# A change to a kernel

A Trainium2 kernel in raw Bass. Each change is traced through the code before it is run; then its result is given, and at the end why.

## The inputs

From the reference program:

~~~python
D_MODEL = 1024
BATCH = 1
SEQ = 512
DEPTH = 2
CHUNK = 64
Q_BLOCK = 128
A_WIDTH = D_MODEL // 2
A_HEADS = 4
A_DK = A_WIDTH // A_HEADS
A_DV = A_WIDTH // A_HEADS
B_WIDTH = D_MODEL - A_WIDTH
B_HEADS = 4
B_HEAD_DIM = B_WIDTH // (2 * B_HEADS)
EVEN_IN = 4 * A_WIDTH + 3 * B_WIDTH
C_HEADS = 16
C_HEAD_DIM = D_MODEL // C_HEADS
ODD_IN = 4 * D_MODEL + C_HEADS
D_FF = -(-8 * D_MODEL // (3 * 256)) * 256
N_EVEN = (DEPTH + 1) // 2
N_ODD = DEPTH // 2
ALPHA = (2 * DEPTH) ** 0.25
BETA = (8 * DEPTH) ** -0.25
MASK_VALUE = -1e30
kernel_name = "hybrid_hgrn2_diffattn_fox_deepnorm"
F32 = jnp.float32
_drawn_inputs = setup_inputs
def setup_inputs(seed: int = 0) -> dict:
    key = jax.random.key(seed)
    ks = jax.random.split(key, 21)
    nrm = lambda k, shape, s: jax.random.normal(k, shape, F32) * s
    d_in = D_MODEL ** -0.5
    return {
        "x": nrm(ks[0], (BATCH, SEQ, D_MODEL), 1.0),
        "even_w_in": nrm(ks[1], (N_EVEN, D_MODEL, EVEN_IN), d_in),
        "even_w_out": nrm(ks[2], (N_EVEN, D_MODEL, D_MODEL), d_in * BETA),
        "hgrn_lb_logits": nrm(ks[3], (N_EVEN, A_WIDTH), 0.1),
        "diff_lq1": nrm(ks[4], (N_EVEN, B_HEAD_DIM), 0.1),
        "diff_lk1": nrm(ks[5], (N_EVEN, B_HEAD_DIM), 0.1),
        "diff_lq2": nrm(ks[6], (N_EVEN, B_HEAD_DIM), 0.1),
        "diff_lk2": nrm(ks[7], (N_EVEN, B_HEAD_DIM), 0.1),
        "hgrn_norm_g": 1.0 + nrm(ks[8], (N_EVEN, A_DV), 0.02),
        "diff_norm_g": 1.0 + nrm(ks[9], (N_EVEN, 2 * B_HEAD_DIM), 0.02),
        "fox_w_in": nrm(ks[10], (N_ODD, D_MODEL, ODD_IN), d_in),
        "fox_w_out": nrm(ks[11], (N_ODD, D_MODEL, D_MODEL), d_in * BETA),
        "fox_b_f": 2.0 + nrm(ks[12], (N_ODD, C_HEADS), 0.1),
        "fox_qnorm_g": 1.0 + nrm(ks[13], (N_ODD, C_HEAD_DIM), 0.02),
        "fox_knorm_g": 1.0 + nrm(ks[14], (N_ODD, C_HEAD_DIM), 0.02),
        "ffn_w1": nrm(ks[15], (DEPTH, D_MODEL, 2 * D_FF), d_in),
        "ffn_w2": nrm(ks[16], (DEPTH, D_FF, D_MODEL), D_FF ** -0.5 * BETA),
        "ln1_g": 1.0 + nrm(ks[17], (DEPTH, D_MODEL), 0.02),
        "ln1_b": nrm(ks[18], (DEPTH, D_MODEL), 0.02),
        "ln2_g": 1.0 + nrm(ks[19], (DEPTH, D_MODEL), 0.02),
        "ln2_b": nrm(ks[20], (DEPTH, D_MODEL), 0.02),
    }
def setup_inputs(seed=0):
    import zlib
    import numpy as np
    out = dict(_drawn_inputs(seed))
    spreads = {}
    factors = {'diff_lq1': 3.054,
     'diff_lk1': 8.0,
     'diff_lq2': 8.0,
     'diff_lk2': 3.491,
     'hgrn_norm_g': 8.0,
     'diff_norm_g': 8.0,
     'fox_b_f': 64.0,
     'fox_qnorm_g': 8.0,
     'fox_knorm_g': 8.0}
    for name, (base, spread) in spreads.items():
        noise = np.random.default_rng([zlib.crc32(name.encode()), seed]).standard_normal(out[name].shape)
        drawn = base * np.exp(spread * noise) if base else spread * noise
        out[name] = __import__('jax').numpy.asarray(drawn.astype(out[name].dtype))
    for name, factor in factors.items():
        out[name] = (out[name] * factor).astype(out[name].dtype)
    return out
~~~

## The kernel

This version passes the check below. Parts that the changes do not touch are left out, as marked.

~~~python
import math
from contextlib import ExitStack
import concourse.bass as bass
from concourse import mybir
F32 = mybir.dt.float32
F32R = mybir.dt.float32r
BF16 = mybir.dt.bfloat16
U16 = mybir.dt.uint16
ALU = mybir.AluOpType
ACT = mybir.ActivationFunctionType
AX_X = mybir.AxisListType.X
P = 128
D = 1024
TS = 512
NT = TS // P
KD = D // P
DEPTH = 2
AH = 4
FH = 16
HD = 64
CHUNK = 64
D_FF = 2816
NF = D_FF // P
ALPHA = (2 * DEPTH) ** 0.25
LAM_INIT = 0.8 - 0.6 * math.exp(-0.3 * 0)
LEVELS = [64, 32, 16, 8, 4, 2, 1]
SLOT = 2048
RAW = 2
RING = 3
PIECES = 4
FOX_LEAD = [("q", 0), ("k", 0), ("v", 0)]
FOX_PARTS = [[("q", 1), ("k", 1), ("v", 2)], [("q", 2), ("k", 2), ("v", 3)], [("q", 3), ("k", 3), ("g", 0)],
             [("g", 1), ("g", 2), ("g", 3)]]
FOX_ORDER = FOX_LEAD + [x for part in FOX_PARTS for x in part]
PAIRS = FH // 2
PART_UNITS = 2 * NT
TINY = 2.0 ** -64
LN_EXP = "natural_log_exp_and_others"
def weight_chunks(w):
    out = []
    def feature_major(stage, m, n0):
        out.append((stage, [(0, m[:, n0:n0 + 256].rearrange("(k p) n -> p k n", p=P), KD, 256)], KD * 256))
    def token_major(stage, m, n0, k0, nk, width=512):
        src = m[k0 * P:(k0 + nk) * P, n0:n0 + width].rearrange("(k p) n -> p k n", p=P)
        out.append((stage, [(0, src, nk, width)], nk * width))
    def columns(stage, m, n0):
        token_major(stage, m, n0, 0, 4)
        token_major(stage, m, n0, 4, 4)
    def tail(l, mixer_out):
        for half in range(2):
            columns(f"out{l}", mixer_out, half * 512)
        for j in range(NF):
            w1 = w["ffn_w1"][l].rearrange("(k p) n -> p k n", p=P)
            out.append((f"up{l}", [(0, w1[:, :, j * P:(j + 1) * P], KD, P),
                                   (KD * P, w1[:, :, D_FF + j * P:D_FF + (j + 1) * P], KD, P)], SLOT))
        for half in range(2):
            k0 = 0
            for nk in ([2, 4, 4, 4, 4, 4], [4, 4, 4, 4, 4, 2])[half]:
                token_major(f"down{l}", w["ffn_w2"][l], half * 512, k0, nk)
                k0 += nk
# ... lines 61 to 88 left out
def build(nc, w, out):
    chunks = weight_chunks(w)
    stage_chunks = {}
    for c, (stage, _, _) in enumerate(chunks):
        stage_chunks.setdefault(stage, []).append(c)
    with ExitStack() as ctx:
        top = [-(-nc.sbuf_base // 32) * 32]
        def at(name, shape, dt, offset):
            return nc.alloc_sbuf_tensor_at(name, shape, dt, offset=offset)
        def place(name, free, dt, size):
            t = at(name, [P, *free], dt, top[0])
            n = size
            for f in free:
                n *= f
            top[0] += -(-n // 32) * 32
            return t
# ... lines 105 to 109 left out
        xT_lo = place("xT_lo", [KD, TS], F32R, 4)
        w_raw = [place(f"w_raw{i}", [SLOT], F32, 4) for i in range(RAW)]
        w_hi = [place(f"w_hi{i}", [SLOT], F32R, 4) for i in range(RING)]
        w_lo = [place(f"w_lo{i}", [SLOT], F32R, 4) for i in range(RING)]
        ident = place("ident", [P], F32, 4)
        ident_bf = place("ident_bf", [P], BF16, 2)
# ... lines 116 to 123 left out
        def take(name, free, dt, at_el):
            t = at(name, [P, *free], dt, arena + 4 * at_el)
            n = 1
            for f in free:
                n *= f
            return t, at_el + n
# ... lines 130 to 177 left out
        banks = ctx.enter_context(nc.psum_tensor("banks", [P, 8, 512], F32))
        psum = [banks[:, b, :] for b in range(8)]
        def sem(name):
            return ctx.enter_context(nc.semaphore(name))
        w_loaded = [sem(f"w_loaded{i}") for i in range(RAW)]
        hi_ready, lo_ready, w_used = sem("hi_ready"), sem("lo_ready"), sem("w_used")
        consts_in, out_done = sem("consts_in"), sem("out_done")
        rows_in = [sem(f"norm{l}_rows_in") for l in range(DEPTH)]
# ... lines 186 to 190 left out
        act_step, dve_step = sem("act_step"), sem("dve_step")
        T_hi, T_lo = sem("T_hi"), sem("T_lo")
        S = {}
        def named(*names):
            for n in names:
                S[n] = sem(n)
        named("norm_done", "o_ready", "first_in", "first_hi", "first_lo", "oe_normed", "oe_z", "oe_hi", "oe_lo", "od_hi", "od_lo", "var_ready", "root_ready", "silu_done", "h_hi", "h_lo", "h_mul",
# ... lines 198 to 201 left out
              "fmax", "fexp", "fnorm", "fpT_a", "fpT_b", "c_split", "c_in", "o_gated", "o_hi", "o_lo")
        chunk_used = {}
        PAIR = {(t, t): t for t in range(NT)} | {(0, 1): 4, (2, 3): 5, (0, 2): 6, (0, 3): 7, (1, 2): 8, (1, 3): 9}
        uses, bank_count, last = {}, [0] * 8, [None] * 8
# ... lines 206 to 222 left out
        N_CONSTS = len(consts)
        block = ctx.enter_context(nc.Block())
        def chunk_at(stage, i=0):
            return stage_chunks[stage][i]
        def hi(c, a, n):
            return w_hi[c % RING][:, a:a + n]
        def lo(c, a, n):
            return w_lo[c % RING][:, a:a + n]
        units = []
        for h in range(0, AH, 2):
# ... lines 233 to 251 left out
        D_UNITS = AH * NT
        diff_pieces = [(c, p) for c in (stage_chunks["b_k"][1], *stage_chunks["a_g"]) for p in range(PIECES)]
        def pieces_at(s):
            return diff_pieces[s:s + 1]
        def gate_slot(h):
            return diff_pieces.index((stage_chunks["a_g"][h // 2], 2 * (h % 2) + 1))
        def gate_of(s, lag):
            for h in range(AH):
                if gate_slot(h) + lag == s:
                    return h
            return None
        def keys_at(s):
            for c, p in pieces_at(s) if s >= 0 else []:
                if chunks[c][0] == "b_k" and p % 2 == 1:
                    return groups_of(c)[p // 2]
            return None
        SPARE_BANK_UNIT = len(diff_pieces) - 3
        DIFF_ROUND = {1: stage_chunks["a_g"][1], 4: stage_chunks["out0"][0], 8: stage_chunks["out0"][1],
                      12: stage_chunks["out0"][2], D_UNITS + 2: stage_chunks["out0"][3]}
        def pieces_of(part):
            return [(c, p) for name, i in part for c in stage_chunks[f"fox{name}{i}"] for p in range(PIECES)]
        F_UNITS = PAIRS * NT
# ... lines 274 to 282 left out
        SCORE_BANKS = [(5, 6), (5, 7), (6, 7)]
        def heads_at(i):
            if not 0 <= i < len(fox_steps) or fox_steps[i][0] is None:
                return None
            c, p = fox_steps[i][0]
            stage = chunks[c][0]
            if stage[3] not in "qk":
                return None
            part, j = "qk".index(stage[3]), int(stage[4])
            return part, j, p, (2 * j + part) * NT + p
        def values_at(i):
            if not 0 <= i < len(fox_steps) or fox_steps[i][0] is None:
                return None
            c, p = fox_steps[i][0]
            stage = chunks[c][0]
            return (stage, p) if stage[3] == "v" and stage_chunks[stage][-1] == c else None
        def gate_at(i):
            if not 0 <= i < len(fox_steps) or fox_steps[i][0] is None:
                return None
            c, p = fox_steps[i][0]
            stage = chunks[c][0]
            return 2 * int(stage[4]) + p // 2 if stage[3] == "g" and p % 2 == 1 else None
        TURN_LAG = 4
        round_at = {}
        for i, (piece, _) in enumerate(fox_steps):
            if piece:
                c, p = piece
                if c == chunk_at("foxk0") and p % 2 == 0:
                    round_at[i] = c + 1 + p // 2
                elif c != chunk_at("foxk0") and p == (3 if chunks[c][0] == "foxv0" else 1):
                    round_at[i] = c + 2
        lo_behind = {}
        for i, c in round_at.items():
            at = i - 3 if c == chunk_at("foxv0") else i - 2
            end = 2 if c == chunk_at("foxv0") else 3
# ... lines 318 to 326 left out
        def nth(kinds, u):
            return sum(1 for k, _, _ in units[:u] if k in kinds)
        MM = ("diag", "level", "near", "far")
        def unit_of(kind, h, n=0):
            return units.index((kind, h, n))
        def groups_of(c):
            stage = chunks[c][0]
            i = stage_chunks[stage].index(c)
            if stage.startswith("foxg"):
                return [(stage, 0), (stage, 1)]
            if stage in ("a_f", "a_q", "a_g", "b_q", "b_k"):
                return [(stage, 2 * i), (stage, 2 * i + 1)]
            if i % 2 == 1:
                return [(stage, t) for t in range(NT)]
            return []
        def targets(ap, b):
            return ap.rearrange("p t (n two b) -> p t n two b", two=2, b=b)[:, :, :, 1, :]
        def segments(h, z):
            if z == 1:
                return fT[:, h, :].rearrange("p (n two) -> p n two", two=2)
            at_el = TS - 2 * TS // z
            return spans[:, h % 2, at_el:at_el + TS // z].rearrange("p (n two) -> p n two", two=2)
        def span_of(h, t):
            at_el = TS - 2 * TS // P + t
            return spans[:, h % 2, at_el:at_el + 1]
        def halves(ap, b):
            return ap.rearrange("p (n two b) -> p n two b", two=2, b=b)
        def silu_buf(j):
            return silu_g[:, j, :]
        def h_buf(j):
            return psum[4 + j % 2]
        @block.tensor
        def _(pe):
            mm = nc.tensor.matmul
            def open_bank(key, bank, reader):
                if last[bank]:
                    who, count = last[bank]
                    pe.wait_ge(freed[who][bank], count)
                read_count[reader][bank] += 1
                bank_count[bank] += 1
                last[bank] = (reader, read_count[reader][bank])
                uses[key] = (bank, bank_count[bank], reader)
                return psum[bank]
            def close_bank(key, ins):
                ins.then_inc(bank_full[uses[key][0]], 1)
            def used_with_bank(c, key):
                chunk_used[c] = (bank_full[uses[key][0]], uses[key][1])
            alone = [0]
            def used_alone(c, ins):
                ins.then_inc(w_used, 1)
                alone[0] += 1
                chunk_used[c] = (w_used, alone[0])
            gid = [0]
            gemm_banks = [4]
            def next_gemm_bank():
                gid[0] += 1
                return (gid[0] - 1) % gemm_banks[0]
            def products(acc, l_hi, l_lo, r_hi, r_lo, first, final):
                mm(acc, l_hi, r_lo, start=first, stop=False)
                mm(acc, l_lo, r_hi, start=False, stop=False)
                return mm(acc, l_hi, r_hi, start=False, stop=final)
            def weights_in(c):
                pe.wait_ge(hi_ready, c + 1)
                pe.wait_ge(lo_ready, c + 1)
            def feature_chunk(c, reader):
                stage, _, _ = chunks[c]
                weights_in(c)
                for j, key in enumerate(groups_of(c)):
# ... lines 395 to 405 left out
            def token_chunk(c, reader, src_hi, src_lo, k_base, first, final, width=512, places=None):
                stage, _, size = chunks[c]
                nk = size // width
                weights_in(c)
# ... lines 410 to 430 left out
            def columns(stage, reader, src_hi=xT_hi, src_lo=xT_lo, places=None):
                a, b = stage_chunks[stage]
                yield from token_chunk(a, reader, src_hi, src_lo, 0, True, False, places=places)
                yield from token_chunk(b, reader, src_hi, src_lo, 4, False, True)
            def drain(pieces):
                for _ in pieces:
                    pass
            def turn_tile(tag, t, src, ready, first_bank, rounds=(0, 1)):
                for r in rounds:
                    if r == rounds[0]:
                        ready()
                    key = (tag, t, r)
                    at_bank = first_bank[r] if isinstance(first_bank, tuple) else first_bank + r - rounds[0]
                    acc = open_bank(key, at_bank, "dve")
                    for j in range(4):
                        f = (4 * r + j) * P
                        ins = nc.tensor.transpose(acc[:, j * P:(j + 1) * P], src[:, t, f:f + P], ident[:, :])
                    close_bank(key, ins)
            def wait_tiles(n):
                pe.wait_ge(T_hi, 2 * n)
                pe.wait_ge(T_lo, 2 * n)
            pe.wait_ge(ident_in, 16)
            def turn_x(t):
                turn_tile("x", t, x_res, lambda: pe.wait_ge(x_in[t], 16), 2 * t)
# ... lines 455 to 457 left out
            def turn_normed(tag, step, t, bank):
                turn_tile(tag, t, x_res, lambda: pe.wait_ge(S["norm_done"], step * NT + t + 1), bank)
# ... lines 460 to 464 left out
                def turn(t):
                    turn_tile("o0", t, o_even, lambda: pe.wait_ge(S["o_ready"], t + 1), 2, (1,))
                def begin(t):
                    open_bank(("out0", 1, "acc", t), accs[t], "dve")
                    begun[t] = uses[("out0", 1, "acc", t)]
                    weights_in(c2)
                    tok = slice(t * P, (t + 1) * P)
                    for k in range(4):
                        ins = products(psum[accs[t]][:, :], o_hi_e[:, k, tok], o_lo_e[:, k, tok],
                                       hi(c2, k * 512, 512), lo(c2, k * 512, 512), k == 0, False)
                    if t == NT - 1:
                        used_alone(c2, ins)
                def first(t):
                    pe.wait_ge(S["od_hi"], t + 1)
                    pe.wait_ge(S["od_lo"], t + 1)
                    next(rest)
                src = [(c2, o_hi_e, o_lo_e, 0), (d2, xT_hi, xT_lo, 4)]
                def second(t):
                    acc_bank[t] = begun[t]
                    tail_tile(("out0", 1), t, src, (1,))
                def turn_norm(t, banks):
                    turn_normed("n1_0", 0, t, banks)
# ... lines 487 to 513 left out
                def second(t):
                    open_bank((f"out{l}", 1, "acc", t), (2, 3, 0, 1)[t], "dve")
                    acc_bank[t] = uses[(f"out{l}", 1, "acc", t)]
                    tail_tile((f"out{l}", 1), t, src, parts, True)
                def turn(t):
                    turn_normed(f"n1_{l}", 2 * l, t, turn_banks[t])
# ... lines 520 to 535 left out
            def fox_out():
                a, b, c2, d2 = stage_chunks["out1"]
                drain(first_out[1])
                rest = token_chunk(b, "dve", xT_hi, xT_lo, 4, False, ("out1", 0))
                def first(t):
                    pe.wait_ge(S["o_hi"], PAIRS - 1 + t + 1)
                    pe.wait_ge(S["o_lo"], PAIRS - 1 + t + 1)
                    next(rest)
                out_tiles(1, first, [(c2, o_hi4, o_lo4, 0), (d2, xT_hi, xT_lo, 4)], ((4, 5), (2, 3), (6, 7), (4, 5)))
            def tail_tile(name, t, parts, which, start=False):
# ... lines 546 to 548 left out
                for n in which:
                    c, src_hi, src_lo, k0 = parts[n]
                    if t == 0:
                        weights_in(c)
                    nk = chunks[c][2] // 512
                    for k in range(nk):
                        ins = products(acc, src_hi[:, k0 + k, tok], src_lo[:, k0 + k, tok],
# ... lines 556 to 570 left out
                def turn(t):
                    turn_normed("n2_0", 1, t, 4 + 2 * (t % 2))
# ... lines 573 to 604 left out
            def swiglu(l):
# ... lines 606 to 623 left out
                for i in range(6):
                    pe.wait_ge(S["h_lo"], l * NF + k0 + chunks[cs[i]][2] // 512)
                    drain(token_chunk(cs[i], "dve", hT_hi, hT_lo, k0, i == 0, (f"down{l}", 0) if i == 5 else False))
                    k0 += chunks[cs[i]][2] // 512
                k0 = 0
                for i in range(6, 9):
                    drain(token_chunk(cs[i], "dve", hT_hi, hT_lo, k0, i == 6, False))
                    k0 += chunks[cs[i]][2] // 512
                parts = []
                for i in range(9, 12):
                    parts.append((cs[i], hT_hi, hT_lo, k0))
                    k0 += chunks[cs[i]][2] // 512
                down_tiles(l, parts)
            running = {}
# ... lines 638 to 722 left out
            for kind, a, b in even_seq:
                if kind == "unit":
                    unit_products(a)
                    continue
                stage = chunks[a][0]
                if stage not in pieces:
                    if stage in ("a_i", "b_v"):
# ... lines 730 to 736 left out
            N = D_UNITS
# ... lines 738 to 741 left out
            def turn_gated(h):
                pe.wait_ge(S["oe_normed"], NT)
                acc = open_bank(("oe", h), uses[("a_g", h)][0], "dve")
                for t in range(NT):
                    ins = nc.tensor.transpose(acc[:, t * P:(t + 1) * P], o_even[:, t, h * P:(h + 1) * P], ident[:, :])
                close_bank(("oe", h), ins)
            def diff_values(u):
                h, i = u // NT, u % NT
                if u == 0:
                    pe.wait_ge(S["bv_done"], NT)
                pe.wait_ge(S["pT_done"], u + 1)
                acc = open_bank(("diff", u), uses[("a_g", 2)][0] if u == SPARE_BANK_UNIT else 3, "dve")
                for j in range(i + 1):
                    ins = mm(acc[:, 0:P], pT_diff[:, u % 2, j * P:(j + 1) * P], bv[:, j, h * P:(h + 1) * P],
                             start=j == 0, stop=j == i)
                close_bank(("diff", u), ins)
# ... lines 758 to 794 left out
            def turn_heads(part, j, t, n):
                pe.wait_ge(S["qn_done"], n + 1)
                key = ("heads", n)
                acc = open_bank(key, 3, "act")
                for i in range(2):
                    ins = nc.tensor.transpose(acc[:, i * P:(i + 1) * P], qn[:, n % 3, i * P:(i + 1) * P], ident[:, :])
                close_bank(key, ins)
# ... lines 802 to 822 left out
            def turn_pair(u):
                pe.wait_ge(S["fnorm"], u + 1)
                for m in range(2):
                    acc = open_bank(("fT", u, m), 3 + m, ("act", "dve")[m])
                    for j in range(u % NT + 1):
                        ins = nc.tensor.transpose(acc[:, j * P:(j + 1) * P], p_fox[:, u % 3, m, j * P:(j + 1) * P],
                                                  ident[:, :])
                    close_bank(("fT", u, m), ins)
# ... lines 831 to 848 left out
            for i, (piece, s) in enumerate(fox_steps):
                if piece and i >= 2:
                    stage = chunks[piece[0]][0]
                    if stage not in running:
                        if stage == "foxk0":
# ... lines 854 to 882 left out
        def _(sp):
            def load(c, which=slice(None)):
                if c >= RAW:
                    sp.wait_ge(lo_ready, c - RAW + 1)
                for off, src, a, b in chunks[c][1][which]:
                    dst = w_raw[c % RAW][:, off:off + a * b].rearrange("p (a b) -> p a b", a=a)
                    first = c == 0 and off == 0
                    sp.dma_start(dst, src).then_inc(S["first_in"] if first else w_loaded[c % RAW], 16)
            sp.dma_start(ident[:, :], w["c_ident"]).then_inc(ident_in, 16)
            x = w["x"][0].rearrange("(t p) d -> p t d", p=P)
# ... lines 893 to 901 left out
            def ffn_rows(l):
                sp.wait_ge(*chunk_used[stage_chunks[f"down{l}"][6]])
                for i, name in enumerate(("ln2_g", "ln2_b")):
                    sp.dma_start(rows_ffn[:, i, :], w[name][l:l + 1, :].to_broadcast([P, D])).then_inc(rows_in[l], 16)
            for c in range(2, len(chunks)):
                if c == stage_chunks["down0"][-1] + 1:
                    ffn_rows(0)
# ... lines 909 to 932 left out
        def _(pool):
            for c, (_, _, size) in enumerate(chunks):
                if c > 0:
                    pool.wait_ge(hi_ready, c + 1)
                if c >= RING:
                    pool.wait_ge(*chunk_used[c - RING])
                for a in range(0, size, 512):
                    n = min(512, size - a)
                    behind = lo_behind.get(c, [None] * 4)[a // 512]
                    if behind:
                        pool.wait_ge(S[behind[0]], behind[1])
                    if c == 0 and a == 0:
                        pool.wait_ge(S["first_hi"], 1)
                    if c == 0 and a == size // 2:
                        pool.wait_ge(hi_ready, 1)
                    ins = nc.gpsimd.tensor_tensor(w_lo[c % RING][:, a:a + n], w_raw[c % RAW][:, a:a + n],
                                                  w_hi[c % RING][:, a:a + n].bitcast(F32), ALU.subtract)
                    if c == 0 and a + n < size:
                        ins.then_inc(S["first_lo"], 1)
                ins.then_inc(lo_ready, 1)
        def reader_of(eng, counts):
            def full(key):
                bank, n, _ = uses[key]
                eng.wait_ge(bank_full[bank], n)
                return psum[bank]
            def chain(ins, s):
                ins.then_inc(s, 1)
                counts[id(s)] = counts.get(id(s), 0) + 1
                eng.wait_ge(s, counts[id(s)])
            return full, chain
        @block.scalar
        def _(act):
            counts = {}
            full, chain = reader_of(act, counts)
            step = lambda ins: chain(ins, act_step)
            release = lambda ins, key: chain(ins, freed["act"][uses[key][0]])
            fn = nc.scalar.activation
            rounded = [0]
            loaded = {0: 0, 1: 0}
            need = []
            for c, (_, loads, _) in enumerate(chunks):
                loaded[c % RAW] += 16 * (len(loads) if c else 1)
                need.append(loaded[c % RAW])
            def hi_upto(n):
                while rounded[0] < min(n, len(chunks)):
                    c = rounded[0]
                    act.wait_ge(w_loaded[c % RAW], need[c])
                    if c >= RING:
                        act.wait_ge(*chunk_used[c - RING])
                    size = chunks[c][2]
                    chain(fn(w_hi[c % RING][:, 0:size], w_raw[c % RAW][:, 0:size], ACT.Copy), hi_ready)
                    rounded[0] += 1
            def split_hi(tag, t, rounds=(0, 1)):
                for r in rounds:
                    acc = full((tag, t, r))
                    dst = xT_hi[:, 4 * r:4 * r + 4, t * P:(t + 1) * P]
                    src = acc[:, :].rearrange("p (k n) -> p k n", k=4)
                    if tag == "o0":
                        chain(fn(dst, src, ACT.Copy, scale=gains[:, 1:2]), S["od_hi"])
                    else:
                        chain(fn(dst, src, ACT.Copy), T_hi)
            def root(dst, src, arg_sem, n, done, scale=1.0, bias=0.0):
                act.wait_ge(arg_sem, n)
                step(fn(dst, src, ACT.Ln, scale=scale, bias=bias))
                chain(fn(dst, dst, ACT.Exp, scale=-0.5), done)
            def evac(key, dst, src_fn, func=ACT.Copy, scale=1.0):
                acc = full(key)
                release(fn(dst, src_fn(acc), func, scale=scale), key)
            whole = lambda acc: acc[:, :]
            half = SLOT // 2
            act.wait_ge(S["first_in"], 16)
            chain(fn(w_hi[0][:, 0:half], w_raw[0][:, 0:half], ACT.Copy), S["first_hi"])
            split_hi("x", 0)
            act.wait_ge(w_loaded[0], 16)
            chain(fn(w_hi[0][:, half:SLOT], w_raw[0][:, half:SLOT], ACT.Copy), hi_ready)
            rounded[0] = 1
            for t in range(1, NT):
                split_hi("x", t)
            hi_upto(3)
            act.wait_ge(S["lam_arg"], 1)
            chain(fn(small[:, 0:2], small[:, 0:2], ACT.Exp), S["lam_exp"])
            chain(fn(small[:, 16:20], small[:, 16:20], ACT.Exp), S["lam_exp"])
            def projected(stage, dst, func):
                for h in range(AH):
                    hi_upto(stage_chunks[stage][h // 2] + 3)
                    evac((stage, h), dst[:, h, :], whole, func)
            projected("a_f", kT, ACT.Sigmoid)
# ... lines 1020 to 1023 left out
            def unit_act(u):
                kind, h, n = units[u]
                if kind == "value":
                    acc = full(("value", h))
                    release(fn(o_even[:, :, h * P:(h + 1) * P], acc[:, :].rearrange("p (t n) -> p t n", t=NT),
                               ACT.Copy), ("value", h))
                    for t in range(NT):
                        chain(fn(junk[:, :], o_even[:, t, h * P:(h + 1) * P], ACT.Square,
                                 accum_out=stats[:, t, h:h + 1]), S["ms_done"] if t == NT - 1 else act_step)
            due = []
            for kind, a, b in even_seq:
# ... lines 1035 to 1037 left out
                for key in due:
                    dst = {"a_i": iv, "b_v": bv, "b_q": bqT, "b_k": bkT}[key[0]]
                    if key[0] == "b_v" and key[1] == 0:
                        act.wait_ge(S["lam_arg"], 1)
                    release(fn(dst[:, key[1], :], full(key), ACT.Copy, scale=HD ** -0.5 if key[0] == "b_q" else 1.0), key)
                    act.sem_inc(S[{"a_i": "i_done", "b_v": "bv_done", "b_q": "bq_done", "b_k": "bk_done"}[key[0]]], 1)
                due = []
                hi_upto(a + 2 if b < 2 else a + 3) if b == 1 or b == 3 else None
                g = groups_of(a)
                if len(g) == 2:
                    due = [g[0]] if b == 1 else [g[1]] if b == 3 else []
                elif g:
                    due = [g[b]]
            for key in due:
                evac(key, bqT[:, key[1], :], whole, ACT.Copy, HD ** -0.5)
                act.sem_inc(S["bq_done"], 1)
            N = D_UNITS
            root(stats[:, :, 8:12], stats[:, :, 0:4], S["ms_done"], AH, S["root_ready"], 1.0 / P, eps_ln[:, 1:2])
            nc.scalar.preload_act_table_set("exp_and_others")
            for s in range(N + 4):
                if 4 <= s < N + 4:
                    u = s - 4
                    acc = full(("diff", u))
                    chain(fn(junk[:, :], acc[:, 0:P], ACT.Square, scale=stats[:, u % NT, 13:14],
                             accum_out=stats[:, u % NT, u // NT:u // NT + 1]), S["ms_done"])
                key = keys_at(s - 1)
                if key:
                    evac(key, bkT[:, key[1], :], whole)
                    act.sem_inc(S["bk_done"], 1)
                h = gate_of(s, 2)
                if h is not None:
                    act.wait_ge(S["oe_z"], h + 1)
                    chain(fn(o_hi_e[:, h, :], a_gate[:, h, :], ACT.Copy), S["oe_hi"])
                if s < N:
                    i = s % NT
                    n = (i + 1) * P
                    if s == 0:
                        act.wait_ge(S["act_free"], 1)
                    if s >= 2:
                        act.wait_ge(S["mix_done"], s - 1)
                    if s >= 3:
                        bank, cnt, _ = uses[("pT", s - 3)]
                        act.wait_ge(bank_full[bank], cnt)
                    for m in range(2):
                        act.wait_ge(S["max_done"], s + 1)
                        key = ("score", s, m)
                        acc = full(key)
                        c = 24 + 4 * (s % 2) + m
                        ins = fn(p_map[:, s % 3, m, 0:n], acc[:, 0:n], ACT.Exp, bias=small[:, c:c + 1],
                                 accum_out=small[:, c + 2:c + 3])
                        release(ins, key)
                    act.sem_inc(S["exp_done"], 1)
                if 2 <= s < N + 2:
                    u = s - 2
                    n = (u % NT + 1) * P
                    acc = full(("pT", u))
                    if u >= 2:
                        bank, cnt, _ = uses[("diff", u - 2)]
                        act.wait_ge(bank_full[bank], cnt)
                    release(fn(pT_diff[:, u % 2, 0:n], acc[:, 0:n], ACT.Copy), ("pT", u))
                    act.sem_inc(S["pT_done"], 1)
                h = gate_of(s, 0)
                if h is not None:
                    chain(fn(a_gate[:, h, :], full(("a_g", h))[:, :], ACT.Tanh, scale=0.5), S["gate_done"])
                if s in DIFF_ROUND:
                    hi_upto(DIFF_ROUND[s] + 1)
                if s == N - 1:
                    nc.scalar.preload_act_table_set(LN_EXP)
            root(stats[:, :, 8:12], stats[:, :, 0:4], S["ms_done"], AH + D_UNITS, S["root_ready"], 1.0 / P,
                 eps_ln[:, 1:2])
            def mixer_tail(l):
                if l == 0:
                    even_tail()
                    return
                hi_upto(stage_chunks[f"out{l}"][3] + 1)
                tag, up = f"n1_{l}", stage_chunks[f"up{l}"][0]
                ln_root(2 * l, 0)
                ln_root(2 * l, 1)
                split_hi(tag, 0)
                split_hi(tag, 1)
                hi_upto(up + 1)
                ln_root(2 * l, 2)
                hi_upto(up + 2)
                ln_root(2 * l, 3)
                split_hi(tag, 2)
                split_hi(tag, 3)
                hi_upto(up + 3)
            def even_tail():
                up = stage_chunks["up0"][0]
                for t in range(3):
                    split_hi("o0", t, (1,))
                ln_root(0, 0)
                split_hi("o0", 3, (1,))
                ln_root(0, 1)
                split_hi("n1_0", 0)
                hi_upto(up + 1)
                split_hi("n1_0", 1)
                ln_root(0, 2)
                hi_upto(up + 2)
                split_hi("n1_0", 2)
                ln_root(0, 3)
                hi_upto(up + 3)
                split_hi("n1_0", 3)
            def ln_root(step_n, t):
                root(stats[:, t, 14:15], stats[:, t, 13:14], S["ln_arg"], step_n * NT + t + 1, S["ln_done"],
                     bias=eps_ln[:, 0:1])
            def norm_act(tag, step_n, after):
                nc.scalar.preload_act_table_set(LN_EXP)
                for t in range(NT):
                    if t == NT - 2 and tag != "n2_1":
                        hi_upto(after + 1)
                    ln_root(step_n, t)
                    if t >= 1 and tag != "n2_1":
                        split_hi(tag, t - 1)
                    if t == NT - 2:
                        hi_upto(after + 2)
                if tag != "n2_1":
                    split_hi(tag, NT - 1)
                hi_upto(after + 3)
            def swiglu_act(l):
                for j, c in enumerate(stage_chunks[f"up{l}"]):
                    hi_upto(c + 2)
                    acc = full((f"up{l}", j, 0))
                    release(fn(silu_buf(j), acc[:, :], ACT.Silu), (f"up{l}", j, 0))
                    act.sem_inc(S["silu_done"], 1)
                    hi_upto(c + 3)
                    if j >= 1:
                        act.wait_ge(S["h_mul"], l * NF + j)
                        chain(fn(hT_hi[:, j - 1, :], h_buf(j - 1), ACT.Copy), S["h_hi"])
                act.wait_ge(S["h_mul"], l * NF + NF)
                chain(fn(hT_hi[:, NF - 1, :], h_buf(NF - 1), ACT.Copy), S["h_hi"])
                cs = stage_chunks[f"down{l}"]
                hi_upto(cs[-1] + 1)
                norm_act(f"n2_{l}", 2 * l + 1, cs[-1] + 1)
            mixer_tail(0)
            swiglu_act(0)
            def out_hi(f, tok=slice(0, TS), n=0):
                act.wait_ge(S["o_gated"], f + n + 1)
                dst = o_hi4[:, f, tok] if f < 4 else xT_hi[:, f, tok]
                chain(fn(dst, oT[:, f, tok], ACT.Copy, scale=0.5), S["o_hi"])
            def prob_copy(u):
                n = (u % NT + 1) * P
                acc = full(("fT", u, 0))
                if u >= 2:
                    full(("fv", u - 2))
                release(fn(pT_fox[:, u % 2, 0, 0:n], acc[:, 0:n], ACT.Copy), ("fT", u, 0))
                act.sem_inc(S["fpT_a"], 1)
            def turned_heads(part, j, t, n):
                acc = full(("heads", n))
                dst = qk[:, j % 2, part, :, t * P:(t + 1) * P]
                src = acc[:, 0:256].rearrange("p (k n) -> p k n", k=2)
                release(fn(dst, src, ACT.Copy, scale=gains[:, 4 + part:5 + part]), ("heads", n))
                act.sem_inc(S["qk_done"], 1)
            for i, (piece, s) in enumerate(fox_steps):
                if i == 0:
                    continue
                if values_at(i - 1):
                    stage, t = values_at(i - 1)
                    m, width = int(stage[4]), 512 if stage == "foxv0" else 256
                    evac((stage, t), v_all[:, t, 256 * m:256 * m + width], lambda acc: acc[:, 0:width])
                    act.sem_inc(S["v_done"], 1)
                if heads_at(i - 1):
                    part, j, t, n = heads_at(i - 1)
                    key = (f"fox{'qk'[part]}{j}", t)
                    if n >= 2:
                        act.wait_ge(S["qn_done"], n - 1)
                    evac(key, q_raw[:, n % 2, :], lambda acc: acc[:, 0:256])
                    chain(fn(sq[:, n % 2, :], q_raw[:, n % 2, :], ACT.Square), S["sq_done"])
                if heads_at(i - TURN_LAG):
                    turned_heads(*heads_at(i - TURN_LAG))
                if i in round_at:
                    hi_upto(round_at[i] + 1)
                if heads_at(i - 1):
                    n = heads_at(i - 1)[3]
                    root(fox_ms[:, n % 2, 1, :], fox_ms[:, n % 2, 0, :], S["qsum"], n + 1, S["qroot"], 1.0 / HD,
                         eps_ln[:, 1:2])
                    if n == 4 * 2 * NT - 1:
                        nc.scalar.preload_act_table_set("exp_and_others")
                if i == 2 * NT:
                    act.wait_ge(S["f_arg"], 1)
                    step(fn(gate_T[0:FH, 1, :], gate_T[0:FH, 1, :], ACT.Exp))
                if i == 2 * NT + 1:
                    nc.scalar.preload_act_table_set("natural_log")
                    chain(fn(gate_T[0:FH, 1, :], gate_T[0:FH, 1, :], ACT.Ln, bias=gains[0:FH, 2:3]), S["f_ln"])
                    nc.scalar.preload_act_table_set(LN_EXP)
                if i == 2 * NT + 3:
                    act.wait_ge(S["c_split"], 1)
                    for k in range(3):
                        nc.scalar.dma_start(c_rows[HD + k * FH:HD + (k + 1) * FH, :], c_parts[0:FH, k, :]
                                            ).then_inc(S["c_in"], 16)
                f = gate_at(i - 1)
                if f is not None:
                    if f >= 2:
                        act.wait_ge(S["o_gated"], f - 1)
                    evac((f"foxg{f // 2}", f % 2), gT[:, f % 2, :], whole, ACT.Tanh, 0.5)
                    act.sem_inc(S["g_done"], 1)
                    if f == 2:
                        out_hi(0)
                    if 2 <= f <= 4:
                        out_hi(f - 1)
                    if f == PAIRS - 1:
                        out_hi(4)
                        out_hi(5)
                if s is not None and s < F_UNITS:
                    n = (s % NT + 1) * P
                    act.wait_ge(S["fmax"], s + 1)
                    if s >= 3:
                        full(("fT", s - 3, 1))
                    for m in range(2):
                        c = 2 * (s % 4) + m
                        key = ("fs", s, m)
                        ins = fn(p_fox[:, s % 3, m, 0:n], full(key)[:, 0:n], ACT.Exp, bias=small[:, 16 + c:17 + c],
                                 accum_out=small[:, 24 + c:25 + c])
                        release(ins, key)
                    act.sem_inc(S["fexp"], 1)
                if s is not None and 2 <= s < F_UNITS + 2:
                    prob_copy(s - 2)
                if s == F_UNITS - 1:
                    out_hi(PAIRS - 2)
                if s == F_UNITS - 2:
                    hi_upto(stage_chunks["out1"][2] + 1)
                if s == F_UNITS + 2:
                    hi_upto(stage_chunks["out1"][3] + 1)
                if s is not None and s >= F_UNITS - 1:
                    t = s - (F_UNITS - 1)
                    out_hi(PAIRS - 1, slice(t * P, (t + 1) * P), t)
            nc.scalar.preload_act_table_set(LN_EXP)
            mixer_tail(1)
            swiglu_act(1)
            o = out[0].rearrange("(t p) d -> p t d", p=P)
            act.wait_ge(S["norm_done"], 4 * NT + 1)
            nc.scalar.dma_start(o[:, NT - 1, D // 2:D], x_res[:, NT - 1, D // 2:D]).then_inc(out_done, 16)
        @block.vector
        def _(dve):
            counts = {}
            full, chain = reader_of(dve, counts)
            step = lambda ins: chain(ins, dve_step)
            release = lambda ins, key: chain(ins, freed["dve"][uses[key][0]])
            v = nc.vector
            tt, ts, stt = v.tensor_tensor, v.tensor_scalar, v.scalar_tensor_tensor
            split = [0]
            def split_lo(tag, t, rounds=(0, 1)):
                for r in rounds:
                    split[0] += 1
                    acc = full((tag, t, r))
                    dve.wait_ge(T_hi, split[0])
                    tok = slice(t * P, (t + 1) * P)
                    dst = xT_lo[:, 4 * r:4 * r + 4, tok]
                    high = xT_hi[:, 4 * r:4 * r + 4, tok].bitcast(F32)
                    src = acc[:, :].rearrange("p (k n) -> p k n", k=4)
                    release(tt(dst, src, high, ALU.subtract), (tag, t, r))
                    dve.sem_inc(T_lo, 1)
            def split_mixed(t):
                acc = full(("o0", t, 1))
                dve.wait_ge(S["od_hi"], t + 1)
                tok = slice(t * P, (t + 1) * P)
                ins = stt(xT_lo[:, 4:8, tok], acc[:, :].rearrange("p (k n) -> p k n", k=4), gains[:, 1:2],
                          xT_hi[:, 4:8, tok].bitcast(F32), ALU.mult, ALU.subtract)
                release(ins, ("o0", t, 1))
                dve.sem_inc(S["od_lo"], 1)
            def refine(r, var, tmp):
                step(tt(tmp, r, r, ALU.mult))
                step(tt(tmp, tmp, var, ALU.mult))
                step(ts(tmp, tmp, -0.5, 1.5, ALU.mult, ALU.add))
                step(tt(r, r, tmp, ALU.mult))
# ... lines 1303 to 1339 left out
            def multiplied(kind, h, n=0):
                bank, cnt, _ = uses[("unit", unit_of(kind, h, n))]
                dve.wait_ge(bank_full[bank], cnt)
            def widen(h, z):
                seg = segments(h, z)
                nb = TS // (2 * z)
                q, k = halves(qT[:, h, :], z)[:, :, 1, :], halves(kT[:, h, :], z)[:, :, 0, :]
                tt(q, q, seg[:, :, 0:1].to_broadcast([P, nb, z]), ALU.mult)
                tt(k, k, seg[:, :, 1:2].to_broadcast([P, nb, z]), ALU.mult)
                wide = segments(h, 2 * z).rearrange("p n two -> p (n two)")
                chain(tt(wide, seg[:, :, 0], seg[:, :, 1], ALU.mult), S["decayed"])
# ... lines 1351 to 1393 left out
            def head_roots(n):
                total, r, tmp = stats[:, :, 0:4], stats[:, :, 8:12], stats[:, :, 16:20]
                dve.wait_ge(S["root_ready"], n)
                step(stt(tmp, r, -0.5 / P, r, ALU.mult, ALU.mult))
                step(stt(tmp, total, P * 1e-6, tmp, ALU.add, ALU.mult))
                step(stt(r, tmp, 1.5, r, ALU.add, ALU.mult))
            def norm_heads(t, part, done):
                o = o_even[:, t, 512 * part:512 * (part + 1)].rearrange("p (h d) -> p h d", h=AH)
                chain(tt(o, o, stats[:, t, 8:12].unsqueeze(2).to_broadcast([P, AH, P]), ALU.mult), done)
            U = len(units)
# ... lines 1404 to 1409 left out
            N = D_UNITS
# ... lines 1411 to 1459 left out
            def add_left(key, t, half):
                xs = x_res[:, t, half * 512:(half + 1) * 512]
                release(stt(xs, xs, ALPHA, full(key)[:, :], ALU.mult, ALU.add), key)
                step(v.bn_stats(stats[:, t, 6 * half:6 * half + 6], xs))
# ... lines 1464 to 1536 left out
            def lo_h(l, j):
                dve.wait_ge(S["h_hi"], l * NF + j + 1)
                chain(tt(hT_lo[:, j, :], h_buf(j), hT_hi[:, j, :].bitcast(F32), ALU.subtract), S["h_lo"])
            mixer_tail(0)
            swiglu_dve(0)
            def square_sums(part, j, t, n):
                dve.wait_ge(S["sq_done"], n + 1)
                m = fox_ms[:, n % 2, :, :]
                chain(v.tensor_reduce(m[:, 0, :], sq[:, n % 2, :].rearrange("p (h d) -> p h d", h=4), AX_X, ALU.add),
                      S["qsum"])
            def fox_heads(part, j, t, n):
                m = fox_ms[:, n % 2, :, :]
                dve.wait_ge(S["qroot"], n + 1)
                total, r, tmp = m[:, 0, :], m[:, 1, :], m[:, 2, :]
                step(stt(tmp, r, -0.5 / HD, r, ALU.mult, ALU.mult))
                step(stt(tmp, total, HD * 1e-6, tmp, ALU.add, ALU.mult))
                step(stt(r, tmp, 1.5, r, ALU.add, ALU.mult))
                if n >= 3:
                    full(("heads", n - 3))
                chain(tt(qn[:, n % 3, :].rearrange("p (h d) -> p h d", h=4),
                         q_raw[:, n % 2, :].rearrange("p (h d) -> p h d", h=4),
                         m[:, 1, :].unsqueeze(2).to_broadcast([P, 4, HD]), ALU.mult), S["qn_done"])
            def out_gate(f, src, tok=slice(0, TS)):
                dve.wait_ge(S["g_done"], f + 1)
                return stt(oT[:, f, tok], gT[:, f % 2, tok], 1.0, src, ALU.add, ALU.mult)
            def out_lo(f, tok=slice(0, TS), n=0):
                dve.wait_ge(S["o_hi"], f + n + 1)
                high = o_hi4[:, f, tok] if f < 4 else xT_hi[:, f, tok]
                dst = o_lo4[:, f, tok] if f < 4 else xT_lo[:, f, tok]
                chain(stt(dst, oT[:, f, tok], 0.5, high.bitcast(F32), ALU.mult, ALU.subtract), S["o_lo"])
# ... lines 1567 to 1644 left out
_INS = ["x", "even_w_in", "even_w_out", "hgrn_lb_logits", "diff_lq1", "diff_lk1", "diff_lq2", "diff_lk2",
# ... lines 1646 to 1669 left out
def kernel(**inputs):
# ... lines 1671 to 1676 left out
    for name, a in [(n, inputs[n]) for n in _INS] + list(_constants().items()):
        a = _np.ascontiguousarray(a)
        arrays[f"in_{name}_dram"] = a
        args[name] = nc.dram_tensor(f"in_{name}_dram", a.shape, _mybir.dt.from_np(a.dtype),
                                    kind="ExternalInput").ap()
    out = nc.dram_tensor("out_0_dram", (1, TS, D), F32, kind="ExternalOutput").ap()
# ... lines 1683 to 1686 left out
~~~

## The check

Each version is built for the chip and then run in the instruction-level simulator with its race detector on. The run must end, and the outputs must be finite and agree with the reference within bounds. A version can fail by a data race, a semaphore race, a deadlock, NaN or inf, wrong values, a read of memory that it has not written, or a refusal by the build. The simulator fills memory that was never written with NaN and refuses most reads of bytes that still belong to an earlier tile. The race detector takes semaphore waits and drains, with what follows from them, as order. Queue order serves between TensorE's matmuls and transposes, except in the row-tile case below; on another engine it does not order a compute instruction's write after an earlier compute instruction's read, whatever the distance. It also counts as data races, when nothing orders them, two engines on one PSUM bank and 32-partition quadrant, reads included; two matmuls from different row tiles of one tiling mode into one bank and quadrant; and two Pool instructions in which different Q7 cores both read or both write the same 16 partitions, the cores being counted from each operand's start partition. A wait on an engine's compute instruction covers its earlier compute instructions. Most reads of SBUF or PSUM bytes last written under another tensor's name are refused, padding included.

## Change 1, to the kernel above

~~~diff
--- before.py
+++ after.py
@@ -973,6 +973,20 @@
             for c, (_, loads, _) in enumerate(chunks):
                 loaded[c % RAW] += 16 * (len(loads) if c else 1)
                 need.append(loaded[c % RAW])
+            def hi_left(c):
+                hi_upto(c)
+                if rounded[0] > c:
+                    return
+                act.wait_ge(w_loaded[c % RAW], need[c])
+                act.wait_ge(*chunk_used[c - RING])
+                n = chunks[c][2] // 2
+                step(fn(w_hi[c % RING][:, 0:n], w_raw[c % RAW][:, 0:n], ACT.Copy))
+            def hi_right(c):
+                if rounded[0] > c:
+                    return
+                n = chunks[c][2] // 2
+                chain(fn(w_hi[c % RING][:, n:2 * n], w_raw[c % RAW][:, n:2 * n], ACT.Copy), hi_ready)
+                rounded[0] += 1
             def hi_upto(n):
                 while rounded[0] < min(n, len(chunks)):
                     c = rounded[0]
@@ -1087,6 +1101,8 @@
                                  accum_out=small[:, c + 2:c + 3])
                         release(ins, key)
                     act.sem_inc(S["exp_done"], 1)
+                if s - 1 in DIFF_ROUND:
+                    hi_right(DIFF_ROUND[s - 1])
                 if 2 <= s < N + 2:
                     u = s - 2
                     n = (u % NT + 1) * P
@@ -1100,7 +1116,7 @@
                 if h is not None:
                     chain(fn(a_gate[:, h, :], full(("a_g", h))[:, :], ACT.Tanh, scale=0.5), S["gate_done"])
                 if s in DIFF_ROUND:
-                    hi_upto(DIFF_ROUND[s] + 1)
+                    hi_left(DIFF_ROUND[s])
                 if s == N - 1:
                     nc.scalar.preload_act_table_set(LN_EXP)
             root(stats[:, :, 8:12], stats[:, :, 0:4], S["ms_done"], AH + D_UNITS, S["root_ready"], 1.0 / P,
@@ -1206,7 +1222,7 @@
                 if heads_at(i - TURN_LAG):
                     turned_heads(*heads_at(i - TURN_LAG))
                 if i in round_at:
-                    hi_upto(round_at[i] + 1)
+                    hi_left(round_at[i])
                 if heads_at(i - 1):
                     n = heads_at(i - 1)[3]
                     root(fox_ms[:, n % 2, 1, :], fox_ms[:, n % 2, 0, :], S["qsum"], n + 1, S["qroot"], 1.0 / HD,
@@ -1250,6 +1266,8 @@
                                  accum_out=small[:, 24 + c:25 + c])
                         release(ins, key)
                     act.sem_inc(S["fexp"], 1)
+                if i in round_at:
+                    hi_right(round_at[i])
                 if s is not None and 2 <= s < F_UNITS + 2:
                     prob_copy(s - 2)
                 if s == F_UNITS - 1:
~~~

### Trace

1. The diff, hunk by hunk.
- Hunk 1 adds `hi_left(c)` and `hi_right(c)` on ScalarE. They touch `w_hi[c % 3]`, `w_raw[c % 2]`, `w_loaded`, `chunk_used`, `act_step`, `hi_ready` and the build-time counter `rounded`.
- Hunk 2 calls `hi_right(DIFF_ROUND[s - 1])` in the diff loop, after the exps of unit s.
- Hunk 3 replaces `hi_upto(DIFF_ROUND[s] + 1)` by `hi_left(DIFF_ROUND[s])`.
- Hunk 4 replaces `hi_upto(round_at[i] + 1)` by `hi_left(round_at[i])` in the fox loop.
- Hunk 5 calls `hi_right(round_at[i])` after the fox exps of the same i.

2. Coverage of one chunk. With `n = chunks[c][2] // 2`, the left copy writes `[0:n]` and the right writes `[n:2 * n]`. A 2048-element slot gives 0..1023 and 1024..2047. The sizes in the printed builders are KD*256 = 2048, nk*width (512 by default) and SLOT, all even. For nk = 2 it is 1024, so 512 and 512. No element is missed. The operands are the same SBUF fp32 to F32R Copy as in `hi_upto`, and opening chunk 0 is already copied in such halves.

3. Does the counter stay right? `hi_left(c)` first runs `hi_upto(c)`, leaving `rounded[0] >= c`. If it exceeds c, both halves return and the chunk was copied whole earlier. If it equals c, the left half is emitted and the counter stays at c. `hi_right(c)` emits the other half and raises it to c+1. A call between them that raised the counter would only cause a whole copy, and `hi_right` would return. In the diff loop, the code from the end of s to the exps of s+1 holds no `hi_upto`. In the fox loop, the part between the calls holds none either; `hi_upto(stage_chunks["out1"][2] + 1)` comes after `hi_right`.

4. Is every left matched by a right? Diff loop: `range(N + 4)` is 0..19 and the keys are 1, 4, 8, 12 and 18. The rights fall at 2, 5, 9, 13 and 19. Those at s = 19 lie outside `if s < N` and inside the loop, since `if s - 1 in DIFF_ROUND` sits at loop level. The last pair therefore completes. Fox loop: both calls share the test `i in round_at`, and `i == 0` skips both. If `round_at[0]` exists, the next `hi_left` copies the missing chunk whole through `hi_upto(c)`, as `hi_upto(c + 1)` did.

5. Signal order. The left copy is under `step`, so ScalarE waits for its completion on `act_step` before going on. The right copy alone increments `hi_ready`, via `chain(..., hi_ready)`. Pool waits `pool.wait_ge(hi_ready, c + 1)` and PE waits `hi_ready, c + 1` and `lo_ready, c + 1`. Could either see the left half unfinished? No: the right copy is issued only after the `act_step` wait, and its completion releases them. The count is still one increment per chunk.

6. Overwriting the slot. The previous tenant of `w_hi[c % 3]` is c-3. `act.wait_ge(*chunk_used[c - RING])` precedes the left write, and the right follows in the same ScalarE stream. PE took `lo_ready` for c-3 before using it, so Pool's reads of that slot are ordered too. The chunks concerned are far past 3, hence no negative index.

7. Reading the raw slot. `act.wait_ge(w_loaded[c % RAW], need[c])` precedes the left read and covers the entire load. Now the right read is much later: could SP have loaded c+2 over it? SP waits `lo_ready, c - RAW + 1`, which for c+2 is c+1. Pool gives that only after `hi_ready` reaches c+1, so after the right copy.

8. Deadlock in the diff loop. The new delay puts ScalarE's waits for `diff`, `bk`, `oe_z`, `mix_done`, `bank_full`, `max_done` and `score` before `hi_ready` of c. The question is whether PE can need c before producing these.
- `diff_pieces` has 12 slots: b_k[1] at 0..3, a_g[0] at 4..7, a_g[1] at 8..11. The chunk a_g[1] is finished at s = 2, six slots early.
- out0[0] is finished at s = 5 and out0[1] at s = 9. The stationary rows of out0[0], `o_hi_e`, are complete only when `gate_of(s, 2)` has served h = 3: its slot is 11, so s = 13.
- out0[2] is left at 12 and right at 13. `begin` needs all four k of `o_hi_e`, the last written by ScalarE at s = 13, before that iteration's exps. PE could conflict only by asking for out0[2] before score 13. The PE code that places `begin` is left out; the printed data puts it no sooner than the last `oe_hi`. Out0[0], needed for half 0, has to be spent by the s = 18 wait.
- out0[3] is left at 18, right at 19. Between them stands `full(("diff", 15))`. `second` reads out0[3] with `xT_hi` at k0 = 4, filled by `split_hi("o0", ...)` after the final root, which waits on `ms_done` of all 16 diff units. PE issues diff 15 first.

9. Deadlock in the fox loop. Left and right are in one i. Between them stand `qsum`, `f_arg`, `c_split`, `o_gated`, `g_done` sources, `fmax` and the bank waits for `fT` and `fs`. Chunk foxk0 at p = 0 and 2 rounds c+1 and c+2, used at least two pieces later. A later chunk at p = 1 (foxv0 at p = 3) rounds c+2, whose first piece is at least one whole chunk away, four pieces on. `fmax` for s needs scores of the current step, with PE on chunk c. `qsum` n+1 follows from `sq_done`, issued just before in the same iteration. The evac of `foxg` at i-1 uses the current or previous chunk. If `c_split` meets the last piece of foxv0, its source is `f_ln` issued two steps earlier by ScalarE itself, and no piece of foxk1 stands before it. Nothing here requires c+2.

10. Pool pacing. `lo_behind` gives Pool extra waits for each quarter; its contents are partly left out. Pool meets them after `hi_ready` for c, both before and after the change. A later `hi_ready` cannot make an earlier event wait for Pool unless someone needs `lo_ready` of c in the window. SP's load of c+2 does, and its ScalarE reader is at least another round away. For foxk0 the rounds at p = 0 and p = 2 concern neighbouring chunks, so the p = 2 wait depends on the lo of the chunk two before it, whose hi is already done.

11. Extra effects. `act_step` gains increments, but `chain` keeps its own count and waits for it, and no printed engine other than ScalarE waits on that semaphore. Copy after the `natural_log` load: the Trainium skill's ScalarE activation LUT page says cheap functions such as copy are in every table set, so a right half after that preload still computes a copy. No new PSUM access arises.

12. Weighing. Values are identical, every half is ordered by `act_step` then `hi_ready`, and the slack in use is several pieces. The riskiest access is the delayed read of `w_raw[c % RAW][:, n:2 * n]`, closed by `sp.wait_ge(lo_ready, c - RAW + 1)` behind Pool's `hi_ready` wait. The remaining doubt is a cycle around out0[2] at s = 13, where the PE placement is unprinted. The forecast is a pass.

Verdict before the run: it passes the check (chance of passing: 92 in 100).

### Result

The version passed the check. It also gave the right result on a Trainium2 chip.

## Why change 1 passed

A near version failed with a data race:

~~~text
RaceCondition: Single-core race (core 0)
WRITE(w_hi0_56) without proper synchronization with prior op READ(w_hi0_56) which is Pool instruction #215, but this WRITE is only synchronized with Pool instructions through #213.
Prior Instruction I-8646 :  PL TensorTensor wait:S[bank1_full]>=27 out=[dt.float32r@w_lo0_59_set:[[2048, 128], [1, 512]]] in=[dt.float32@w_raw0_54_set:[[2048, 128], [1, 512]], dt.float32@w_hi0_56_set:[[2048, 128], [1, 512]]] op=AluOpType.subtract 
[cut]
~~~

From that version to this one:

~~~diff
--- before.py
+++ after.py
@@ -975,4 +975,7 @@
                 need.append(loaded[c % RAW])
             def hi_left(c):
+                hi_upto(c)
+                if rounded[0] > c:
+                    return
                 act.wait_ge(w_loaded[c % RAW], need[c])
                 act.wait_ge(*chunk_used[c - RING])
@@ -980,4 +983,6 @@
                 step(fn(w_hi[c % RING][:, 0:n], w_raw[c % RAW][:, 0:n], ACT.Copy))
             def hi_right(c):
+                if rounded[0] > c:
+                    return
                 n = chunks[c][2] // 2
                 chain(fn(w_hi[c % RING][:, n:2 * n], w_raw[c % RAW][:, n:2 * n], ACT.Copy), hi_ready)
~~~

The change could break most easily where a scheduled chunk is already rounded. `swiglu_act(0)` calls `norm_act` with `cs[-1] + 1`, the first chunk of the next stage. By its last call, `hi_upto(after + 3)`, that chunk and the two after it have therefore been rounded. The fox stages start with foxq0, fox_f and foxk0, one chunk each, so the third is the foxk0 chunk. `round_at[i] = c + 2` schedules the same chunk at foxq0, p = 1. `if rounded[0] > c: return` in both helpers makes this a no-op, as the old `hi_upto` did.

The near version lacks both guards and `hi_upto(c)`, so it copies the chunk again. `chunk_used[c - RING]` frees only the old tenant of the slot. It does not order ScalarE's second write after Pool's subtract for the same chunk. The message shows a write of `w_hi0` against a Pool read of `w_hi0` and `w_raw0`, which fits a chunk number divisible by 6. By the printed builders that is likely chunk 54 (14 even, 4 out, 22 up and 12 down chunks come first). The message does not identify the writer, so which half raced is open. The deciding rule, from the check, is that a write after another engine's read needs a semaphore order.

The trace in hindsight. The forecast was right. Step 3 decided it: "If it exceeds c, both halves return and the chunk was copied whole earlier". It did not name where this happens (`norm_act`, then foxq0 at p = 1). Steps 6 and 7 close the slot and raw reuse. Recounted: rights at 2, 5, 9, 13 and 19, and the last `oe_hi` at slot 11 + 2 = 13. Step 8 rested on unprinted PE placement, and step 9 on the left-out lines that build `fox_steps` and on left-out PE code of the fox loop. Step 10 rested partly on left-out `lo_behind` lines. The simulator pass settles the deadlock doubts of steps 8, 9 and 10 for the checker, and the separate chip run gave the right result.

To carry over. When a catch-up call such as `hi_upto(n)` is split into halves, check each scheduled call for a chunk that other calls have already rounded. A repeated copy passes the old-tenant wait yet races with the current tenant's readers.
